# A change to a kernel

A Trainium2 kernel in raw Bass. Each change is traced through the code before it is run; then its result is given, and at the end why.

## The inputs

From the reference program:

~~~python
D_MODEL = 2048
BATCH = 1
SEQ = 256
DEPTH = 1
HEAD_DIM = 128
N_MIX_HEADS = D_MODEL // HEAD_DIM
A_HEADS = N_MIX_HEADS // 4
B_HEADS = (N_MIX_HEADS - A_HEADS) // 2
C_HEADS = N_MIX_HEADS - A_HEADS - B_HEADS
A_DK = HEAD_DIM
A_DV = HEAD_DIM
A_W = A_HEADS * A_DK
B_W = B_HEADS * HEAD_DIM
C_W = C_HEADS * HEAD_DIM
MIX_W = A_W + B_W + C_W
IN_SPLITS = [A_W, A_W, A_W, A_W, B_W, B_W, B_W, B_HEADS, C_W, C_W, C_W]
IN_COLS = sum(IN_SPLITS)
A_CHUNK = 64
B_Q_BLOCK = 128
C_BLOCK = 256
C_TOPK = 3
C_Q_BLOCK = 64
D_FF = 5632
CONV_W = 3
PLE_DIM = 256
EPS = 1e-6
TINY = 1e-30
NEG = -1e30
MIX_WIDTH = D_MODEL
ATTN_HEAD_DIM = 64
ATTN_WIDTH = MIX_WIDTH // 2
ATTN_HEADS = ATTN_WIDTH // ATTN_HEAD_DIM
DILATION_PATTERNS = ((128, 1), (512, 4), (2048, 16))
QBLK = 128
GLA_WIDTH = MIX_WIDTH - ATTN_WIDTH
GLA_HEADS = 4
GLA_KEY_WIDTH = GLA_WIDTH // 2
GLA_HEAD_DK = GLA_KEY_WIDTH // GLA_HEADS
GLA_HEAD_DV = GLA_WIDTH // GLA_HEADS
GLA_GATE_RANK = 16
GLA_GATE_TAU = 16.0
def setup_inputs(seed=0):
    out = dict(first_inputs(seed))
    for name, value in second_inputs(seed + 1).items():
        if name != "x":
            out[name + "_2"] = value
    return out
def setup_inputs(seed=0):
    import zlib
    import numpy as np
    out = dict(_drawn_inputs(seed))
    spreads = {}
    factors = {'attn_norm': 3.324,
     'fox_bf': 3.708,
     'hgrn_onorm': 7.82,
     'fox_qnorm': 8.0,
     'fox_knorm': 8.0,
     'moba_qnorm': 8.0,
     'moba_knorm': 8.0,
     'ffn_norm': 3.572,
     'conv_b': 8.0,
     'ple_norm': 200.0,
     'attn_norm_w_2': 4.369,
     'rel_bias_table_2': 13.458,
     'gla_gate_b_fwd_2': 6.519,
     'gla_gate_b_bwd_2': 6.834,
     'gla_norm_w_2': 22.958,
     'ffn_norm_w_2': 15.415,
     'final_norm_w_2': 22.344}
    for name, (base, spread) in spreads.items():
        noise = np.random.default_rng([zlib.crc32(name.encode()), seed]).standard_normal(out[name].shape)
        drawn = base * np.exp(spread * noise) if base else spread * noise
        out[name] = __import__('jax').numpy.asarray(drawn.astype(out[name].dtype))
    for name, factor in factors.items():
        out[name] = (out[name] * factor).astype(out[name].dtype)
    return out
~~~

## The kernel

This version passes the check below. Parts that the changes do not touch are left out, as marked.

~~~python
from contextlib import ExitStack
from math import log
import numpy as np
import concourse.bass as bass
from concourse import mybir
ALU = mybir.AluOpType
ACT = mybir.ActivationFunctionType
F32 = mybir.dt.float32
F32R = mybir.dt.float32r
I8 = mybir.dt.int8
AX_X = mybir.AxisListType.X
P = 128
T = 256
TB = T // P
D = 2048
KT = D // P
FF = 5632
W = 512
NG = FF // W
FT = W // P
EPS = 1e-6
NEG = -1e30
FAR = -1e34
LN_TINY = log(1e-30)
RAW = 4
SPL = 6
AHEAD = 5
HEADS_B = HEADS_C = 6
HEADS_2 = 16
LEVELS = (1, 2, 4, 8, 16, 32, 64)
GRP = 24
BUCKETS = 32
GRW = (1024 + 32) // 3
ZR = 7
ND = 2 * T - 1
# ... lines 36 to 46 left out
    masks = np.zeros((P, 15, P), np.float32)
    masks[:, 0] = i == j
    for n, size in enumerate(LEVELS):
# ... lines 50 to 64 left out
    def __init__(self, weight, col, width, kts, per=2, row0=0, source="x"):
        self.weight, self.col, self.width, self.kts, self.per = weight, col, width, kts, per
        self.row0, self.source = row0, source
        self.chunks = len(kts) // per
# ... lines 69 to 89 left out
def build(nc, g, out, const_f, const_m, hot):
# ... lines 91 to 94 left out
    def lay(panels):
        nonlocal n, q
        begin = n
        for p in panels:
            for j in range(p.chunks):
                straight[n] = (p, q, j)
                n += 1
            ends[n - 1] = q
            q += 1
        return begin, n
# ... lines 105 to 109 left out
    PLE, PLE_END = lay(ple)
    PLE_Q = straight[PLE][1]
    IN2, IN2_END = lay(second)
# ... lines 113 to 117 left out
    TOTAL = n
# ... lines 119 to 123 left out
    VEC_DMAS = 21
    bias_rows = nc.dram_tensor("bias_rows", [HEADS_2, 512], F32, kind="Internal").ap()
    with ExitStack() as ctx:
        def sb(name, shape, dt=F32, stack=ctx):
            return stack.enter_context(nc.sbuf_tensor(name, shape, dt))
        def sem(name):
            return ctx.enter_context(nc.semaphore(name))
        acc = ctx.enter_context(nc.psum_tensor("acc", [P, 4, 512], F32))
        mb = ctx.enter_context(nc.psum_tensor("mb", [P, 4, 512], F32))
# ... lines 133 to 140 left out
        masks = sb("masks", [P, 15, P], I8)
        NV = 5 * KT + 1 + 4 + 8 + 8
        vecs = sb("vecs", [P, NV])
        NORM = [vecs[:, KT * j:KT * (j + 1)] for j in range(5)]
# ... lines 145 to 192 left out
        with ExitStack() as s3:
            tail2 = sb("tail2", [P, TB, 32], F32, s3)
            reg2 = sb("reg2", [P, 12, 1024], F32, s3)
            Z = sb("Z", [P, ZR, 384], F32, s3)
# ... lines 197 to 243 left out
        ohi_ready, olo_ready = sem("ohi_ready"), sem("olo_ready")
        fin_in, fin_done, out_stored = sem("fin_in"), sem("fin_done"), sem("out_stored")
        act_link, dve_link, pool_link = sem("act_link"), sem("dve_link"), sem("pool_link")
        HG = dict(turn_q=8, turn_f=16, levels=22, forget=55, make_o=57)
        PREP1 = {4: 60, 5: 62, 7: 64, 8: 72, 10: 88, 11: 96, 13: 112, 14: 120}
        HEAD1 = [69, 72, 77, 80, 83, 86, 101, 104, 107, 125, 128, 131]
        b = IN2
        PREP2 = {7: b + 84, 8: b + 85, 10: b + 105, 11: b + 106}
        HEAD2 = [b + 87 + 2 * i for i in range(8)] + [b + 108 + 2 * i for i in range(8)]
        OSPLIT = {IN1_END - 8 + s: [s] for s in range(6)} | {OUT1 + 22: [6, 7]}
        OSPLIT |= {IN2_END - 4 + s: [4 + s] for s in range(4)} | {OUT2 + 1: [0, 1], OUT2 + 22: [2, 3]}
        OSPLIT_ORDER = [s for n in sorted(OSPLIT) for s in OSPLIT[n]]
        TAIL1, TAIL2 = FFN1 + 16 + (NG - 1) * GRP, FFN2 + 16 + (NG - 1) * GRP
        TURN = [(-2, 0, 0), (-1, 0, 1), (0, 0, 2), (2, 0, 3)]
# ... lines 258 to 260 left out
        TURN += [(OUT2 + 26, 4, 0), (OUT2 + 30, 4, 2), (FFN2, 4, 1), (FFN2 + 1, 4, 3)]
        LEVELS1 = [(0, hp, lv) for hp in range(2) for lv in range(8)]
        LEVELS2 = [(d, hp, lv) for d in range(2) for hp in range(2) for lv in range(8)]
        VEC = 11
        def level_slot(block, j):
            return HG["levels"] + 2 * j if block == 0 else IN2 + 26 + 3 * j // 2
        def split_slot(k):
            at = TURN[k][0]
            return at + (at >= 0 and at not in (0, 2, FFN1, PLE, IN2, FFN2, FFN2 + 1))
        def chunk_of(value, i):
            return value if i is None else i * GRP + value
        def grown(value, i, step):
            return value if i is None else i * step + value
        def wait_panel(eng, q):
            eng.wait_ge(panel_out[q % 2], q // 2 + 1)
        def wait_h(eng, i, d):
            if i == 0:
                eng.wait_ge(x_in[d], 16)
            elif i == 3:
                eng.wait_ge(ple_added, d + 1)
            else:
                wait_panel(eng, {1: OUT1_Q + 4, 2: FFN1_Q + 6 * NG - 4, 4: OUT2_Q + 4, 5: FFN2_Q + 6 * NG - 4}[i] + d)
        def turned_before(i, pair):
            at = [(j, d) for _, j, d in TURN].index((i, pair // 2))
            return 2 * at + pair % 2 + 1
        def norm_of(q):
            return 0 if q < OUT1_Q else 1 if q < PLE_Q else 2 if q < IN2_Q else 3 if q < OUT2_Q else 4
        def cut(buf, slot, per, width):
            return buf[:, slot, 0:per * width].rearrange("p (k n) -> p k n", k=per)
        def shape_of(n):
            if n in straight:
                return straight[n][0].per, straight[n][0].width
            return 2, W
        def panel_in(t, q):
            return acc[:, 2 * (q % 2) + t, :]
        def region(q):
            j = q if q < IN2_Q else q - IN2_Q
            if q < IN2_Q:
                r = a_reg[:, j, :] if j < 4 else bc_reg[:, j - 4, :]
            else:
                r = reg2[:, max(j - 1, 0), :]
            wide = 384 if q < IN2_Q and j >= 4 else W
            return r.rearrange("p (t n) -> p t n", t=TB), r.rearrange("p (k t) -> p k t", t=T), wide // P
        def o_turned_at(kt, block):
            if block == 0:
                if kt < 4:
                    return a_reg[:, 3, T * kt:T * kt + T]
                hh = kt - 4
                base = 3 * (1 - hh // 3) if hh < HEADS_B else 3 * (hh // 3)
                return bc_reg[:, base, T * (hh % 3):T * (hh % 3) + T]
            if kt >= 8:
                return reg2[:, 4 + (kt - 8) // 4, T * (kt % 4):T * (kt % 4) + T]
            return reg2[:, 6 + 3 * (kt // 4), T * (kt % 4):T * (kt % 4) + T]
        def head(u):
            if u < 12:
                base, s = 6 * (u // 6) + 3 * (u % 6 // 3), T * (u % 3)
                v = bc_reg[:, base + 2, :].rearrange("p (t n) -> p t n", t=TB)[:, :, P * (u % 3):P * (u % 3) + P]
                return bc_reg[:, base, s:s + T], bc_reg[:, base + 1, s:s + T], v, bc_reg[:, base, s:s + T], P
            e = u - 12
            base, s, lo = 6 + 3 * (e // 8), T * (e % 8 // 2), 64 * (e % 2)
            v = reg2[:, base + 2, :].rearrange("p (t n) -> p t n", t=TB)[:, :, 64 * (e % 8):64 * (e % 8) + 64]
            q = reg2[lo:lo + 64, base, s:s + T]
            return q, reg2[lo:lo + 64, base + 1, s:s + T], v, q, 64
        LOGITS = [((0, 128), (128, 256)), ((0, 256), (256, 256))]
        block = ctx.enter_context(nc.Block())
        @block.sync
        def _(sp):
            sp.dma_start(cf[:, :], const_f[:, 0:3 * P]).then_inc(const_in, 16)
            def load_x(d):
                sp.dma_start(h[:, :, W * d:W * d + W], x_d[:, :, W * d:W * d + W]).then_inc(x_in[d], 16)
            def load(n, base, i, src, per, width):
                if i is not None or base >= RAW:
                    sp.wait_ge(lo_ready, n - (RAW - 1))
                sp.dma_start(cut(raw, base % RAW, per, width),
                             src.rearrange("(k p) n -> p k n", p=P)).then_inc(raw_in[base % RAW], 16)
            def load_small():
                rows = []
# ... lines 338 to 345 left out
                for to, src in rows:
                    sp.dma_start(to, src.rearrange("a (k p) -> (a k) p", p=P)).then_inc(vec_in, 16)
                taps = g["conv_w"].rearrange("a c (f p) -> (a c f) p", p=P)
                sp.dma_start(stage[0:88, 1, :], taps[0:88, :]).then_inc(vec_in, 16)
                sp.dma_start(stage[0:44, 2, :], taps[88:132, :]).then_inc(vec_in, 16)
                sp.dma_start(stage[44:88, 2, :], g["conv_b"].rearrange("a (f p) -> (a f) p", p=P)).then_inc(vec_in, 16)
                sp.dma_start(fbias, g["fox_bf"].to_broadcast([P, HEADS_B])).then_inc(vec_in, 16)
                sp.dma_start(causal[:, :], const_f[:, 3 * P:3 * P + 384]).then_inc(vec_in, 16)
                sp.dma_start(alibi[:, :], const_f[:, 3 * P + 384:3 * P + 768]).then_inc(vec_in, 16)
# ... lines 355 to 358 left out
            def load_straight(a, z):
                for n in range(a, z):
                    p, _, j = straight[n]
                    rows = p.kts[j * p.per] * P
                    load(n, n, None, wd[p.weight][rows:rows + p.per * P, p.col:p.col + p.width], p.per, p.width)
# ... lines 364 to 402 left out
        def _(pool):
            links = [0]
            def link(ins):
                links[0] += 1
                ins.then_inc(pool_link, 1)
                pool.wait_ge(pool_link, links[0])
# ... lines 409 to 413 left out
            pool.memset(AT1[:, :, :, :], 0.0).then_inc(at_zero, 1)
            def inverse_root(to, sums, count, done):
                link(pool.tensor_scalar(to, sums, 1.0 / count, EPS, ALU.mult, ALU.add))
                pool.tensor_tensor(to, to, small[:, 0:1].to_broadcast([P, to.shape[1]]), ALU.pow).then_inc(done, 1)
            def norm(i):
                pool.wait_ge(squares_summed, i + 1)
                inverse_root(rstd[i], rstd[i], D, rstd_ready)
            def load_bias(e):
                pool.dma_start(Z[:, e % ZR, :], bass.AP(bias_rows.tensor, 512 * e, [[1, P], [1, 384]])).then_inc(z_in[e % ZR], 16)
# ... lines 423 to 444 left out
        def _(pe):
            def turn(out, in_):
                return pe.transpose(out, in_, ident)
            def multiply(n, base, i, per, width, kts, hi, lo, pair, first, last):
                pe.wait_ge(lo_ready, n + 1)
                wh, wl = cut(w_hi, base % SPL, per, width), cut(w_lo, base % SPL, per, width)
                for k in range(per):
                    for t in range(TB):
                        to = acc[:, 2 * pair + t, 0:width]
                        s = slice(P * t, P * t + P)
                        for m, (xx, ww) in enumerate(((hi, wh), (hi, wl), (lo, wh))):
                            mm = pe.matmul(to, xx[:, kts[k], s], ww[:, k, :], start=first and k == 0 and m == 0,
                                           stop=last and k == per - 1 and m == 2)
                mm.then_inc(mm_done, 1)
            def turn_h(k):
                _, i, d = TURN[k]
                wait_h(pe, i, d)
                if k >= 2:
                    pe.wait_ge(xlo_ready, 2 * (k - 1))
                for m in range(4):
                    for t in range(TB):
                        c = P * (4 * d + m)
                        mm = turn(mb[:, 2 * (k % 2) + m // 2, T * (m % 2) + P * t:T * (m % 2) + P * t + P],
                                  h[:, t, c:c + P])
                    if m % 2:
                        mm.then_inc(h_turned, 1)
            def turn_panel(src, banks, tiles, done):
                for k in range(tiles):
                    for t in range(TB):
                        at = T * k + P * t
                        mm = turn(mb[:, banks + at // 512, at % 512:at % 512 + P], src[:, t, P * k:P * k + P])
                mm.then_inc(done, 1)
            def pair_levels(block, j):
                steps = LEVELS1 if block == 0 else LEVELS2
                d, hp, lv = steps[j]
                k = j + (16 if block else 0)
                X = (X1 if block == 0 else X2)[:, k % 2, :].rearrange("p (h t) -> p h t", h=2)
                pe.wait_ge(x_out, k + 1)
                if j >= 2:
                    pe.wait_ge(pair_kept, (17 if block else 0) + j)
                for e in range(2):
                    if lv == 7:
                        ks, qs = (0, P) if d == 0 else (P, 0)
                        mm = pe.matmul(mb[:, k % 2, P * e:P * e + P], X[:, e, ks:ks + P], X[:, e, qs:qs + P],
                                       start=True, stop=True)
                    else:
                        for t in range(TB):
                            s = slice(P * t, P * t + P)
                            mm = pe.matmul(mb[:, k % 2, 256 * e + P * t:256 * e + P * t + P], X[:, e, s], X[:, e, s],
                                           start=True, stop=True)
                mm.then_inc(pair_made, 1)
            def diagonal(block):
                q, k = (a_reg[:, 0, :], a_reg[:, 1, :]) if block == 0 else (reg2[:, 0, :], reg2[:, 1, :])
                for e in range(4):
                    for t in range(TB):
                        s = slice(T * e + P * t, T * e + P * t + P)
                        to = mb[:, 2 + e // 2, 256 * (e % 2) + P * t:256 * (e % 2) + P * t + P]
                        for again in range(block + 1):
                            mm = pe.matmul(to, k[:, s], q[:, s], start=again == 0, stop=again == block)
                mm.then_inc(pair_made, 1)
            def make_o(block):
                AT = AT1 if block == 0 else AT2
                dv = P if block == 0 else T
                pe.wait_ge(pair_kept, 17 if block == 0 else 50)
                for t in range(TB):
                    for e in range(4):
                        to = mb[:, t, P * e:P * e + P] if block == 0 else mb[:, 2 * t + e // 2, T * (e % 2):T * (e % 2) + T]
                        srcs = [s for s in range(TB) if block == 1 or s <= t]
                        for s in srcs:
                            if block == 0:
                                v = a_reg[:, 2, :].rearrange("p (t n) -> p t n", t=TB)[:, s, P * e:P * e + P]
                            else:
                                v = reg2[:, 2 + e // 2, :].rearrange("p (t n) -> p t n", t=TB)[:, s, T * (e % 2):T * (e % 2) + T]
                            mm = pe.matmul(to, AT[:, e, s, P * t:P * t + P], v, start=s == srcs[0], stop=s == srcs[-1])
                mm.then_inc(o_made, 1)
            def scores(u):
                q, k, _, _, rows = head(u)
                to = mb[:, u % 2, :]
                if u >= 2:
                    pe.wait_ge(logits_out, u - 1)
                fox = u < HEADS_B
                fh = (u + 3) % HEADS_B
                second = u >= 12
                for t, (c, keys) in enumerate(LOGITS[second]):
                    mm = pe.matmul(to[:, c:c + keys], q[:, P * t:P * t + P], k[:, 0:keys], start=True, stop=not fox)
                    if fox:
                        for s in range(t + 1):
                            row = nlf[:, s, fh:fh + 1].to_broadcast([P, P])
                            if s < t:
                                pe.matmul(to[:, c + P:c + 2 * P], row, ones, start=False, stop=False)
                            mm = pe.matmul(to[:, c + P * s:c + P * s + P], row, upto, start=False, stop=s == t)
                return mm
            def turn_probs(u):
                second = u >= 12
                L = (L2 if second else L1)[:, u % 2, :]
                pe.wait_ge(probs_out, u + 1)
                if u >= 2:
                    pe.wait_ge(head_out, u - 1)
                to = mb[:, 2 + u % 2, :]
                if second:
                    spots = [(0, 0), (P, T), (T, P), (T + P, T + P)]
                else:
                    spots = [(0, 0), (P, P), (2 * P, T)]
                for src, dst in spots:
                    mm = turn(to[:, dst:dst + P], L[:, src:src + P])
                mm.then_inc(probs_turned, 1)
            def head_values(u):
                _, _, v, _, rows = head(u)
                second = u >= 12
                WT = (WT2 if second else WT1)[:, u % 2, :]
                lo = 64 * (u % 2) if second else 0
                to = mb[lo:lo + rows, 2 + u % 2, :]
                pe.wait_ge(probs_kept, u + 1)
                pe.matmul(to[:, 0:T], v[:, 0, :], WT[:, 0:T], start=True, stop=False)
                if second:
                    mm = pe.matmul(to[:, 0:T], v[:, 1, :], WT[:, T:2 * T], start=False, stop=True)
                else:
                    mm = pe.matmul(to[:, P:T], v[:, 1, :], WT[:, T:T + P], start=False, stop=True)
                mm.then_inc(head_made, 1)
            def head_steps(n, slots, u0):
                for i, s in enumerate(slots):
# ... lines 566 to 578 left out
                        if u == 20:
                            pe.wait_ge(prep_out, 12)
                        scores(u).then_inc(scores_made, 1)
                    if n == s + 2:
                        turn_probs(u)
                    if n == s + 3:
                        head_values(u)
            def beside(n):
                if n == VEC:
                    pe.wait_ge(vec_in, 16 * VEC_DMAS)
                    pe.wait_ge(dq_out, 1)
                    for k, (s, rows) in enumerate(((0, NV), (1, 88), (2, 88))):
                        mm = pe.transpose(mb[:, 0, P * k:P * k + rows], stage[0:rows, s, :], ident[0:rows, 0:rows])
                    mm.then_inc(vec_turned, 1)
                    pe.matmul(mb[0:HEADS_2, 1, :], table[:, :], hot_sb[:, :], start=True, stop=True).then_inc(rows_made, 1)
                if n == HG["forget"] + 3:
                    pe.wait_ge(forget_out, 1)
                    pe.matmul(mb[:, 3, 0:6], upto, lf[:, 0, :], start=True, stop=True)
                    pe.matmul(mb[:, 3, 6:12], ones, lf[:, 0, :], start=True, stop=False)
                    pe.matmul(mb[:, 3, 6:12], upto, lf[:, 1, :], start=False, stop=True).then_inc(fcum_made, 1)
                if n == HG["turn_q"]:
                    wait_panel(pe, 0)
                    turn_panel(region(0)[0], 0, 4, dq_turned)
                if n == HG["turn_f"]:
                    wait_panel(pe, 1)
                    turn_panel(region(1)[0], 2, 4, dk_turned)
                if n == HG["levels"] - 1:
                    pe.wait_ge(dk_out, 1)
                    pe.wait_ge(rows_out, 1)
                    diagonal(0)
                for j in range(len(LEVELS1)):
                    if n == level_slot(0, j) + 2:
                        pair_levels(0, j)
                if n == HG["make_o"]:
                    make_o(0)
                if n == HG["make_o"] + 4:
                    pe.wait_ge(o_scaled, 1)
                    pe.wait_ge(fcum_out, 1)
# ... lines 617 to 626 left out
                if n == IN2 + 16:
                    wait_panel(pe, IN2_Q + 1)
                    pe.wait_ge(dq_out, 2)
                    for d in range(2):
                        for t in range(TB):
                            mm = turn(mb[0:16, 0, T * d + P * t:T * d + P * t + P], tail2[:, t, 16 * d:16 * d + 16])
                    mm.then_inc(lr_turned, 1)
                if n == IN2 + 18:
                    pe.wait_ge(lr_out, 1)
                    pe.wait_ge(gate_w_in, 32)
                    for d in range(2):
                        for e in range(4):
                            mm = pe.matmul(mb[:, 2 * d + e // 2, T * (e % 2):T * (e % 2) + T],
                                           gate_w[:, d, P * e:P * e + P], lr_t[:, d, :], start=True, stop=True)
                    mm.then_inc(gates_made, 1)
                if n == IN2 + 8:
                    wait_panel(pe, IN2_Q)
                    turn_panel(region(IN2_Q)[0], 0, 4, dq_turned)
                if n == IN2 + 24:
                    wait_panel(pe, IN2_Q + 2)
                    pe.wait_ge(gates_out, 2)
                    turn_panel(region(IN2_Q + 2)[0], 2, 4, dk_turned)
                if n == IN2 + 25:
                    pe.wait_ge(dk_out, 2)
                    pe.wait_ge(dq_out, 2)
                    diagonal(1)
                for j in range(len(LEVELS2)):
                    if n == level_slot(1, j) + 2:
                        pair_levels(1, j)
                if n == IN2 + 77:
                    make_o(1)
                if n == IN2 + 82:
                    pe.wait_ge(o_scaled, 3)
                    src = reg2[:, 0:2, :].rearrange("p r n -> p (r n)").rearrange("p (t n) -> p t n", t=TB)
                    turn_panel(src, 0, 8, o_turned)
                for j, (panel, s) in enumerate(PREP2.items()):
                    if n == s:
                        pe.wait_ge(panel_out[(IN2_Q + panel) % 2], (IN2_Q + panel) // 2 + 1)
# ... lines 665 to 668 left out
                        turn_panel(region(IN2_Q + panel)[0], 2 * (j % 2), 4, prep_turned)
                head_steps(n, HEAD2, 12)
                for k, (at, _, _) in enumerate(TURN):
                    if n == at:
# ... lines 673 to 749 left out
        def _(act):
            links = [0]
            def link(ins):
                links[0] += 1
                ins.then_inc(act_link, 1)
                act.wait_ge(act_link, links[0])
            def split_hi(n, base, i, per, width):
                act.wait_ge(raw_in[base % RAW], grown(16 * (base // RAW + 1), i, 16 * GRP // RAW))
                if i is not None or base >= SPL:
                    act.wait_ge(mm_done, n - (SPL - 1))
                act.activation(cut(w_hi, base % SPL, per, width), cut(raw, base % RAW, per, width),
                               ACT.Copy).then_inc(hi_ready, 1)
            def copy_panel(q, to, func=ACT.Copy, scaled=True, rest=None):
                width = to.shape[2]
                if scaled:
                    act.wait_ge(rstd_ready, norm_of(q) + 1)
                for t in range(TB):
                    scale = rstd[norm_of(q)][:, t:t + 1] if scaled else 1.0
                    ins = act.activation(to[:, t, :], panel_in(t, q)[:, 0:width], func, scale=scale)
                    if rest is not None:
                        ins = act.activation(rest[:, t, :], panel_in(t, q)[:, width:width + rest.shape[2]], func,
                                             scale=scale)
                ins.then_inc(panel_out[q % 2], 1)
            squares = [0]
            def square(i, d):
                wait_h(act, i, d)
                for t in range(TB):
                    if squares[0]:
                        act.wait_ge(squares_out, squares[0])
                    act.activation(junk[:, :], h[:, t, W * d:W * d + W], ACT.Square,
                                   accum_out=sums[:, i % 2, t, d:d + 1]).then_inc(squares_out, 1)
                    squares[0] += 1
# ... lines 782 to 794 left out
            def square_o(block):
                act.wait_ge(pair_made, 17 if block == 0 else 50)
                dv, o_psum = (P, mb[:, 0:2, :]) if block == 0 else (T, mb[:, :, :])
                o_flat = o_psum.rearrange("p a n -> p (a n)")
                X = (X1 if block == 0 else X2)[:, :, :].rearrange("p a n -> p (a n)")
                for g8 in range(8):
                    if g8 >= 4 and dv == T:
                        act.wait_ge(osq_out, 8 + g8 - 3)
                    act.activation(X[:, dv * g8 % 1024:dv * g8 % 1024 + dv], o_flat[:, dv * g8:dv * g8 + dv], ACT.Square,
                                   accum_out=hsq[:, g8:g8 + 1]).then_inc(osq_out, 1)
            def gate_part(x, k, log):
                act.wait_ge(exp_abs if log else neg_abs, k + 1)
                if log:
                    act.activation(x, x, ACT.Ln, bias=1.0).then_inc(log1p_out, 1)
                else:
                    act.activation(x, x, ACT.Exp, scale=1.0 if k else -1.0).then_inc(exp_abs, 1)
            def level_exp(blk, j):
                k = j + 16 * blk
                X = (X1 if blk == 0 else X2)[:, k % 2, :]
                act.wait_ge(expo_out, k + 1)
                act.activation(X, X, ACT.Exp).then_inc(exp_out, 1)
            def head_steps(n, slots, u0):
                for i, s in enumerate(slots):
                    u = u0 + i
                    second = u >= 12
                    L = (L2 if second else L1)[:, u % 2, :]
                    WT = (WT2 if second else WT1)[:, u % 2, :]
# ... lines 822 to 825 left out
                            ins = act.activation(L[:, c:c + keys], L[:, c:c + keys], ACT.Exp,
                                                 bias=negmax[:, at:at + 1], accum_out=rowsum[:, at:at + 1])
                        ins.then_inc(exps_out, 1)
                    if n == s + 3:
                        act.wait_ge(probs_turned, u + 1)
                        if u >= 2:
                            act.wait_ge(head_made, u - 1)
                        width = 512 if second else 384
                        act.activation(WT[:, 0:width], mb[:, 2 + u % 2, 0:width], ACT.Copy).then_inc(probs_kept, 1)
                    if n == s + 4:
                        _, _, _, o, rows = head(u)
                        lo = 64 * (u % 2) if second else 0
                        act.wait_ge(head_made, u + 1)
                        act.activation(o, mb[lo:lo + rows, 2 + u % 2, 0:T], ACT.Copy).then_inc(head_out, 1)
            def beside(n):
# ... lines 841 to 922 left out
                if n == IN2 + 23:
                    for d in range(2):
                        gate_part(gate_abs[d], d + 1, True)
                if n == IN2 + 9:
                    act.wait_ge(dq_turned, 2)
                    act.activation(reg2[:, 0, :], mb[:, 0:2, :].rearrange("p a n -> p (a n)"), ACT.Copy,
                                   scale=float(P) ** -0.5).then_inc(dq_out, 1)
                if n == IN2 + 25:
                    act.wait_ge(dk_turned, 2)
                    act.activation(reg2[:, 1, :], mb[:, 2:4, :].rearrange("p a n -> p (a n)"), ACT.Copy).then_inc(dk_out, 1)
                for j in range(len(LEVELS2)):
# ... lines 934 to 936 left out
                    wait_panel(act, IN2_Q + 6)
                    wait_panel(act, IN2_Q + 5)
                    act.activation(gr, gr, ACT.Silu).then_inc(og_out, 1)
                if n == IN2 + 78:
                    act.wait_ge(o_made, 2)
                    act.activation(reg2[:, 0:2, :].rearrange("p a n -> p (a n)"), mb[:, :, :].rearrange("p a n -> p (a n)"),
                                   ACT.Copy).then_inc(o_out, 1)
                if n == IN2 + 79:
                    square_o(1)
                if n == IN2 + 83:
                    act.wait_ge(o_turned, 2)
                    for kt in range(8):
                        ins = act.activation(o_turned_at(8 + kt, 1), mb[:, kt // 2, T * (kt % 2):T * (kt % 2) + T], ACT.Copy,
                                             scale=gla_gain[:, kt:kt + 1])
                    ins.then_inc(o_kept, 1)
                for j, (panel, s) in enumerate(PREP2.items()):
                    if n == s + 1:
                        act.wait_ge(prep_turned, 8 + j + 1)
                        src = mb[:, 2 * (j % 2):2 * (j % 2) + 2, :].rearrange("p a n -> p (a n)")
                        act.activation(reg2[:, panel - 1, :], src, ACT.Copy,
                                       scale=64.0 ** -0.5 if j % 2 == 0 else 1.0).then_inc(prep_out, 1)
                head_steps(n, HEAD2, 12)
# ... lines 959 to 983 left out
                if n == FFN2:
                    act.dma_start(fin_g[:, :], g["final_norm_w_2"].rearrange("(a d) -> a d", a=1)
                                  .to_broadcast([P, D])).then_inc(fin_in, 16)
                if TAIL2 < n and (n - TAIL2) % 2 == 0:
                    square(5, (n - TAIL2) // 2 - 1)
# ... lines 989 to 994 left out
            def split_ahead(n):
                m = n + AHEAD
                if m < TOTAL:
                    per, width = shape_of(m)
                    split_hi(m, m, None, per, width)
            def straight_part(a, z):
                for n in range(a, z):
                    split_ahead(n)
                    beside(n)
            def ffn_part(which, base, base_q):
                groups = NG * which
                norm_no = 1 if which == 0 else 4
                def group(i, first, last):
# ... lines 1008 to 1012 left out
                    def split_hidden(n):
                        act.wait_ge(mm_done, n)
                        if which == 0:
                            act.wait_ge(prod_done, NG if last else grown(1, i, 1))
                            src = cv[:, :, :].rearrange("p a n -> p (a n)")
                        else:
                            act.wait_ge(up_turned, groups + NG if last else grown(groups + 1, i, 1))
                            src = mb[:, 0:2, :].rearrange("p a n -> p (a n)")
                        act.activation(h_hi[:, :, :].rearrange("p a n -> p (a n)"), src, ACT.Copy).then_inc(hhi_ready, 1)
                    if last:
                        split_hidden(at + 16)
# ... lines 1024 to 1087 left out
        def _(dve):
            links = [0]
            def link(ins):
                links[0] += 1
                ins.then_inc(dve_link, 1)
                dve.wait_ge(dve_link, links[0])
            def split_lo(n, base, i, per, width):
                dve.wait_ge(hi_ready, n + 1)
                dve.tensor_tensor(cut(w_lo, base % SPL, per, width), cut(raw, base % RAW, per, width),
                                  cut(w_hi, base % SPL, per, width).bitcast(F32), ALU.subtract).then_inc(lo_ready, 1)
            def add_panel(q, col):
                for t in range(TB):
                    to = h[:, t, col:col + W]
                    ins = dve.tensor_tensor(to, panel_in(t, q), to, ALU.add)
                return ins
            def sum_squares(i):
                dve.wait_ge(squares_out, 4 * TB * (i + 1))
                dve.tensor_reduce(rstd[i], sums[:, i % 2, :, :], AX_X, ALU.add).then_inc(squares_summed, 1)
            def turned_lo(k):
                _, i, d = TURN[k]
                for pair in range(2):
                    dve.wait_ge(xhi_ready, 2 * k + pair + 1)
                    for m in (2 * pair, 2 * pair + 1):
                        kt = 4 * d + m
                        ins = dve.scalar_tensor_tensor(x_lo[:, kt, :], mb[:, 2 * (k % 2) + m // 2, T * (m % 2):T * (m % 2) + T],
                                                       NORM[i][:, kt:kt + 1], x_hi[:, kt, :].bitcast(F32),
                                                       ALU.mult, ALU.subtract)
                    ins.then_inc(xlo_ready, 1)
                if i and k % 4 == 3:
                    sum_squares(i)
            def level_parts(blk, j):
                d, hp, lv = (LEVELS1 if blk == 0 else LEVELS2)[j]
                k = j + 16 * blk
                B = (B1 if blk == 0 else (BF2, BB2)[d])[:, 512 * hp:512 * hp + 512]
                X = (X1 if blk == 0 else X2)[:, k % 2, :]
                return d, hp, lv, k, B, X
# ... lines 1124 to 1146 left out
                def whole(c):
                    return r[:, :, c, e0:e0 + 1].to_broadcast([P, 2, 64])
# ... lines 1149 to 1153 left out
            def level_mult(blk, j):
                d, hp, lv, k, B, X = level_parts(blk, j)
                size = LEVELS[lv] if lv < 7 else P
                q, kk = (a_reg[:, 0, :], a_reg[:, 1, :]) if blk == 0 else (reg2[:, 0, :], reg2[:, 1, :])
                x = X.rearrange("p (b s l) -> p b s l", s=2, l=size)
                dve.wait_ge(exp_out, k + 1)
                for half, src in ((d, kk), (1 - d, q)):
                    s = src[:, 512 * hp:512 * hp + 512].rearrange("p (b s l) -> p b s l", s=2, l=size)
                    ins = dve.tensor_tensor(x[:, :, half, :], x[:, :, half, :], s[:, :, half, :], ALU.mult)
                ins.then_inc(x_out, 1)
            def level_keep(blk, j):
                d, hp, lv, k, _, _ = level_parts(blk, j)
                A = (AT1 if blk == 0 else AT2)[:, :, :, :].rearrange("p h s (a l) -> p h (s a) l", l=P)
                dve.wait_ge(pair_made, (17 if blk else 0) + 1 + j + 1)
                dve.wait_ge(pair_kept, (17 if blk else 0) + 1 + j)
                if lv == 7:
                    dve.tensor_copy(A[:, 2 * hp:2 * hp + 2, 1 + d, :], mb[:, k % 2, 0:256].rearrange("p (h l) -> p h l", h=2))\
                        .then_inc(pair_kept, 1)
                    return
                for e in range(2):
                    ins = dve.copy_predicated(A[:, 2 * hp + e, 0:4:3, :],
                                              masks[:, 1 + 7 * d + lv:2 + 7 * d + lv, :].to_broadcast([P, 2, P]),
                                              mb[:, k % 2, 256 * e:256 * e + 256].rearrange("p (b l) -> p b l", b=2))
                ins.then_inc(pair_kept, 1)
            def diagonal_keep(blk):
                A = (AT1 if blk == 0 else AT2)[:, :, :, :].rearrange("p h s (a l) -> p h (s a) l", l=P)
                dve.wait_ge(pair_made, (17 if blk else 0) + 1)
                dve.wait_ge(at_zero, blk + 1)
                for e in range(4):
                    ins = dve.copy_predicated(A[:, e, 0:4:3, :], masks[:, 0:1, :].to_broadcast([P, 2, P]),
                                              mb[:, 2 + e // 2, 256 * (e % 2):256 * (e % 2) + 256].rearrange("p (b l) -> p b l", b=2))
                ins.then_inc(pair_kept, 1)
            def scan(B, src, back):
                for e in range(4):
                    a, z = B[:, T * e:T * e + T], src[:, T * e:T * e + T]
                    if back:
                        a, z = a[:, ::-1], z[:, ::-1]
                    ins = dve.tensor_tensor_scan(a, scanm[:, :], z, 0.0, ALU.mult, ALU.add)
                ins.then_inc(decay_out, 1)
            def head_steps(n, slots, u0):
                for i, s in enumerate(slots):
                    u = u0 + i
                    second = u >= 12
                    L = (L2 if second else L1)[:, u % 2, :]
                    if n == s + 1:
                        S = mb[:, u % 2, :]
# ... lines 1200 to 1216 left out
                        for t, (c, keys) in enumerate(LOGITS[second]):
                            at = 2 * (u % 2) + t
                            ins = dve.tensor_reduce(negmax[:, at:at + 1], L[:, c:c + keys], AX_X, ALU.max, negate=True)
                        ins.then_inc(logits_out, 1)
                    if n == s + 2:
                        dve.wait_ge(exps_out, u + 1)
                        at = 2 * (u % 2)
                        link(dve.reciprocal(rowinv[:, at:at + 2], rowsum[:, at:at + 2]))
# ... lines 1225 to 1228 left out
            def beside(n):
# ... lines 1230 to 1245 left out
                if n == HG["turn_f"] + 4:
# ... lines 1247 to 1254 left out
                    scan(B1, LG1, False)
                if n == HG["levels"]:
                    dve.wait_ge(decay_out, 1)
                if n == HG["levels"]:
                    diagonal_keep(0)
                for j in range(len(LEVELS1)):
                    if n == level_slot(0, j):
# ... lines 1262 to 1264 left out
                    if n == level_slot(0, j) + 3:
                        level_keep(0, j)
                if n == HG["make_o"] + 3:
                    dve.wait_ge(orstd, 1)
                    dve.wait_ge(o_out, 1)
# ... lines 1270 to 1287 left out
                if n in (IN2 + 20, IN2 + 21):
                    d = n - IN2 - 20
                    B = (BF2, BB2)[d][:, :]
                    dve.wait_ge(gates_out, d + 1)
                    dve.scalar_tensor_tensor(gate_abs[d], B, -1.0, B, ALU.mult, ALU.min).then_inc(neg_abs, 1)
                if n in (IN2 + 24, IN2 + 25):
                    d = n - IN2 - 24
                    B, X = (BF2, BB2)[d][:, :], gate_abs[d]
# ... lines 1296 to 1298 left out
                    scan((BF2, BB2)[d], X, d == 1)
                if n == IN2 + 26:
                    dve.wait_ge(decay_out, 3)
                    diagonal_keep(1)
                for j in range(len(LEVELS2)):
                    if n == level_slot(1, j):
                        level_expo(1, j)
                    if n == level_slot(1, j) + 1:
                        level_mult(1, j)
                    if n == level_slot(1, j) + 3:
                        level_keep(1, j)
                if n in (IN2 + 80, IN2 + 81):
                    dve.wait_ge(orstd, 2)
                    dve.wait_ge(o_out, 2)
                    dve.wait_ge(og_out, 2)
                    t = n - IN2 - 80
                    for e in range(4):
                        o = reg2[:, t, T * e:T * e + T]
                        ins = dve.scalar_tensor_tensor(o, o, hrs[:, 4 * t + e:4 * t + e + 1], gr[:, t, T * e:T * e + T],
                                                       ALU.mult, ALU.mult)
                    ins.then_inc(o_scaled, 1)
                head_steps(n, HEAD2, 12)
                if n in OSPLIT:
                    blk = n >= IN2
# ... lines 1323 to 1350 left out
            def split_ahead(n):
                m = n + AHEAD
                if m < TOTAL:
                    per, width = shape_of(m)
                    split_lo(m, m, None, per, width)
            def straight_part(a, z):
                for n in range(a, z):
                    split_ahead(n)
                    beside(n)
# ... lines 1360 to 1368 left out
                    def split_hidden():
                        dve.wait_ge(hhi_ready, groups + NG if last else grown(groups + 1, i, 1))
                        src = (cv[:, :, :] if which == 0 else mb[:, 0:2, :]).rearrange("p a n -> p (a n)")
                        dve.tensor_tensor(h_lo[:, :, :].rearrange("p a n -> p (a n)"), src,
                                          h_hi[:, :, :].rearrange("p a n -> p (a n)").bitcast(F32), ALU.subtract)\
                            .then_inc(hlo_ready, 1)
# ... lines 1375 to 1437 left out
NAMES = ["x", "p", "attn_norm", "w_in", "fox_bf", "lb_logits", "hgrn_onorm", "fox_qnorm", "fox_knorm",
# ... lines 1439 to 1442 left out
def kernel(**inputs):
# ... lines 1444 to 1447 left out
    def give(name, a):
        arrays[name] = a
        return nc.dram_tensor(name, a.shape, mybir.dt.from_np(a.dtype), kind="ExternalInput").ap()
    for name in NAMES:
        aps[name] = give(f"in_{name}", np.ascontiguousarray(inputs[name]))
    cf, masks, hot = shape_constants()
    consts = [give("const_f", cf), give("const_m", masks), give("const_hot", hot)]
    out = nc.dram_tensor("out", (1, T, D), F32, kind="ExternalOutput").ap()
# ... lines 1456 to 1459 left out
~~~

## The check

Each version is built for the chip and then run in the instruction-level simulator with its race detector on. The run must end, and the outputs must be finite and agree with the reference within bounds. A version can fail by a data race, a semaphore race, a deadlock, NaN or inf, wrong values, a read of memory that it has not written, or a refusal by the build. The simulator fills memory that was never written with NaN and refuses most reads of bytes that still belong to an earlier tile. The race detector takes semaphore waits and drains, with what follows from them, as order. Queue order serves between TensorE's matmuls and transposes, except in the row-tile case below; on another engine it does not order a compute instruction's write after an earlier compute instruction's read, whatever the distance. It also counts as data races, when nothing orders them, two engines on one PSUM bank and 32-partition quadrant, reads included; two matmuls from different row tiles of one tiling mode into one bank and quadrant; and two Pool instructions in which different Q7 cores both read or both write the same 16 partitions, the cores being counted from each operand's start partition. A wait on an engine's compute instruction covers its earlier compute instructions. Most reads of SBUF or PSUM bytes last written under another tensor's name are refused, padding included.

## Change 1, to the kernel above

~~~diff
--- before.py
+++ after.py
@@ -244,12 +244,12 @@
         ohi_ready, olo_ready = sem("ohi_ready"), sem("olo_ready")
         fin_in, fin_done, out_stored = sem("fin_in"), sem("fin_done"), sem("out_stored")
         act_link, dve_link, pool_link = sem("act_link"), sem("dve_link"), sem("pool_link")
-        HG = dict(turn_q=8, turn_f=16, levels=22, forget=55, make_o=57)
+        HG = dict(turn_q=9, turn_f=17, levels=23, forget=55, make_o=57)
         PREP1 = {4: 60, 5: 62, 7: 64, 8: 72, 10: 88, 11: 96, 13: 112, 14: 120}
         HEAD1 = [69, 72, 77, 80, 83, 86, 101, 104, 107, 125, 128, 131]
         b = IN2
-        PREP2 = {7: b + 84, 8: b + 85, 10: b + 105, 11: b + 106}
-        HEAD2 = [b + 87 + 2 * i for i in range(8)] + [b + 108 + 2 * i for i in range(8)]
+        PREP2 = {7: b + 80, 8: b + 81, 10: b + 103, 11: b + 104}
+        HEAD2 = [b + 83 + 2 * i for i in range(8)] + [b + 106 + 2 * i for i in range(8)]
         OSPLIT = {IN1_END - 8 + s: [s] for s in range(6)} | {OUT1 + 22: [6, 7]}
         OSPLIT |= {IN2_END - 4 + s: [4 + s] for s in range(4)} | {OUT2 + 1: [0, 1], OUT2 + 22: [2, 3]}
         OSPLIT_ORDER = [s for n in sorted(OSPLIT) for s in OSPLIT[n]]
@@ -263,7 +263,7 @@
         LEVELS2 = [(d, hp, lv) for d in range(2) for hp in range(2) for lv in range(8)]
         VEC = 11
         def level_slot(block, j):
-            return HG["levels"] + 2 * j if block == 0 else IN2 + 26 + 3 * j // 2
+            return HG["levels"] + 2 * j if block == 0 else IN2 + 26 + 11 * j // 8
         def split_slot(k):
             at = TURN[k][0]
             return at + (at >= 0 and at not in (0, 2, FFN1, PLE, IN2, FFN2, FFN2 + 1))
@@ -488,10 +488,12 @@
                         mm = pe.matmul(mb[:, k % 2, P * e:P * e + P], X[:, e, ks:ks + P], X[:, e, qs:qs + P],
                                        start=True, stop=True)
                     else:
+                        size = LEVELS[lv]
+                        xq = X[:, e, :].rearrange("p (t b s l) -> p t b s l", t=TB, s=2, l=size)
                         for t in range(TB):
-                            s = slice(P * t, P * t + P)
-                            mm = pe.matmul(mb[:, k % 2, 256 * e + P * t:256 * e + P * t + P], X[:, e, s], X[:, e, s],
-                                           start=True, stop=True)
+                            c = P * e + 64 * t
+                            to = mb[:, k % 2, c:c + 64].rearrange("p (b l) -> p b l", l=size)
+                            mm = pe.matmul(to, X[:, e, P * t:P * t + P], xq[:, t, :, 1 - d, :], start=True, stop=True)
                 mm.then_inc(pair_made, 1)
             def diagonal(block):
                 q, k = (a_reg[:, 0, :], a_reg[:, 1, :]) if block == 0 else (reg2[:, 0, :], reg2[:, 1, :])
@@ -579,9 +581,9 @@
                         if u == 20:
                             pe.wait_ge(prep_out, 12)
                         scores(u).then_inc(scores_made, 1)
-                    if n == s + 2:
+                    if n == s + 3:
                         turn_probs(u)
-                    if n == s + 3:
+                    if n == s + 4:
                         head_values(u)
             def beside(n):
                 if n == VEC:
@@ -602,7 +604,7 @@
                 if n == HG["turn_f"]:
                     wait_panel(pe, 1)
                     turn_panel(region(1)[0], 2, 4, dk_turned)
-                if n == HG["levels"] - 1:
+                if n == HG["levels"]:
                     pe.wait_ge(dk_out, 1)
                     pe.wait_ge(rows_out, 1)
                     diagonal(0)
@@ -639,23 +641,23 @@
                             mm = pe.matmul(mb[:, 2 * d + e // 2, T * (e % 2):T * (e % 2) + T],
                                            gate_w[:, d, P * e:P * e + P], lr_t[:, d, :], start=True, stop=True)
                     mm.then_inc(gates_made, 1)
-                if n == IN2 + 8:
+                if n == IN2 + 9:
                     wait_panel(pe, IN2_Q)
                     turn_panel(region(IN2_Q)[0], 0, 4, dq_turned)
-                if n == IN2 + 24:
+                if n == IN2 + 25:
                     wait_panel(pe, IN2_Q + 2)
                     pe.wait_ge(gates_out, 2)
                     turn_panel(region(IN2_Q + 2)[0], 2, 4, dk_turned)
-                if n == IN2 + 25:
+                if n == IN2 + 26:
                     pe.wait_ge(dk_out, 2)
                     pe.wait_ge(dq_out, 2)
                     diagonal(1)
                 for j in range(len(LEVELS2)):
                     if n == level_slot(1, j) + 2:
                         pair_levels(1, j)
-                if n == IN2 + 77:
+                if n == IN2 + 73:
                     make_o(1)
-                if n == IN2 + 82:
+                if n == IN2 + 74:
                     pe.wait_ge(o_scaled, 3)
                     src = reg2[:, 0:2, :].rearrange("p r n -> p (r n)").rearrange("p (t n) -> p t n", t=TB)
                     turn_panel(src, 0, 8, o_turned)
@@ -826,13 +828,13 @@
                             ins = act.activation(L[:, c:c + keys], L[:, c:c + keys], ACT.Exp,
                                                  bias=negmax[:, at:at + 1], accum_out=rowsum[:, at:at + 1])
                         ins.then_inc(exps_out, 1)
-                    if n == s + 3:
+                    if n == s + 4:
                         act.wait_ge(probs_turned, u + 1)
                         if u >= 2:
                             act.wait_ge(head_made, u - 1)
                         width = 512 if second else 384
                         act.activation(WT[:, 0:width], mb[:, 2 + u % 2, 0:width], ACT.Copy).then_inc(probs_kept, 1)
-                    if n == s + 4:
+                    if n == s + 5:
                         _, _, _, o, rows = head(u)
                         lo = 64 * (u % 2) if second else 0
                         act.wait_ge(head_made, u + 1)
@@ -923,11 +925,11 @@
                 if n == IN2 + 23:
                     for d in range(2):
                         gate_part(gate_abs[d], d + 1, True)
-                if n == IN2 + 9:
+                if n == IN2 + 10:
                     act.wait_ge(dq_turned, 2)
                     act.activation(reg2[:, 0, :], mb[:, 0:2, :].rearrange("p a n -> p (a n)"), ACT.Copy,
                                    scale=float(P) ** -0.5).then_inc(dq_out, 1)
-                if n == IN2 + 25:
+                if n == IN2 + 26:
                     act.wait_ge(dk_turned, 2)
                     act.activation(reg2[:, 1, :], mb[:, 2:4, :].rearrange("p a n -> p (a n)"), ACT.Copy).then_inc(dk_out, 1)
                 for j in range(len(LEVELS2)):
@@ -937,13 +939,13 @@
                     wait_panel(act, IN2_Q + 6)
                     wait_panel(act, IN2_Q + 5)
                     act.activation(gr, gr, ACT.Silu).then_inc(og_out, 1)
-                if n == IN2 + 78:
+                if n == IN2 + 74:
                     act.wait_ge(o_made, 2)
                     act.activation(reg2[:, 0:2, :].rearrange("p a n -> p (a n)"), mb[:, :, :].rearrange("p a n -> p (a n)"),
                                    ACT.Copy).then_inc(o_out, 1)
-                if n == IN2 + 79:
+                if n == IN2 + 75:
                     square_o(1)
-                if n == IN2 + 83:
+                if n == IN2 + 75:
                     act.wait_ge(o_turned, 2)
                     for kt in range(8):
                         ins = act.activation(o_turned_at(8 + kt, 1), mb[:, kt // 2, T * (kt % 2):T * (kt % 2) + T], ACT.Copy,
@@ -1170,10 +1172,12 @@
                     dve.tensor_copy(A[:, 2 * hp:2 * hp + 2, 1 + d, :], mb[:, k % 2, 0:256].rearrange("p (h l) -> p h l", h=2))\
                         .then_inc(pair_kept, 1)
                     return
+                size = LEVELS[lv]
+                mask = masks[:, 1 + 7 * d + lv, :].rearrange("p (b s l) -> p b s l", s=2, l=size)[:, :, 1 - d, :]
                 for e in range(2):
-                    ins = dve.copy_predicated(A[:, 2 * hp + e, 0:4:3, :],
-                                              masks[:, 1 + 7 * d + lv:2 + 7 * d + lv, :].to_broadcast([P, 2, P]),
-                                              mb[:, k % 2, 256 * e:256 * e + 256].rearrange("p (b l) -> p b l", b=2))
+                    to = A[:, 2 * hp + e, 0:4:3, :].rearrange("p t (b s l) -> p t b s l", s=2, l=size)[:, :, :, 1 - d, :]
+                    src = mb[:, k % 2, P * e:P * e + P].rearrange("p (t b l) -> p t b l", t=TB, l=size)
+                    ins = dve.copy_predicated(to, mask.unsqueeze(1).to_broadcast([P, TB, 64 // size, size]), src)
                 ins.then_inc(pair_kept, 1)
             def diagonal_keep(blk):
                 A = (AT1 if blk == 0 else AT2)[:, :, :, :].rearrange("p h s (a l) -> p h (s a) l", l=P)
@@ -1218,7 +1222,7 @@
                             at = 2 * (u % 2) + t
                             ins = dve.tensor_reduce(negmax[:, at:at + 1], L[:, c:c + keys], AX_X, ALU.max, negate=True)
                         ins.then_inc(logits_out, 1)
-                    if n == s + 2:
+                    if n == s + 3:
                         dve.wait_ge(exps_out, u + 1)
                         at = 2 * (u % 2)
                         link(dve.reciprocal(rowinv[:, at:at + 2], rowsum[:, at:at + 2]))
@@ -1255,7 +1259,7 @@
                     scan(B1, LG1, False)
                 if n == HG["levels"]:
                     dve.wait_ge(decay_out, 1)
-                if n == HG["levels"]:
+                if n == HG["levels"] + 1:
                     diagonal_keep(0)
                 for j in range(len(LEVELS1)):
                     if n == level_slot(0, j):
@@ -1299,6 +1303,7 @@
                     scan((BF2, BB2)[d], X, d == 1)
                 if n == IN2 + 26:
                     dve.wait_ge(decay_out, 3)
+                if n == IN2 + 27:
                     diagonal_keep(1)
                 for j in range(len(LEVELS2)):
                     if n == level_slot(1, j):
@@ -1307,11 +1312,11 @@
                         level_mult(1, j)
                     if n == level_slot(1, j) + 3:
                         level_keep(1, j)
-                if n in (IN2 + 80, IN2 + 81):
+                if n in (IN2 + 76, IN2 + 77):
                     dve.wait_ge(orstd, 2)
                     dve.wait_ge(o_out, 2)
                     dve.wait_ge(og_out, 2)
-                    t = n - IN2 - 80
+                    t = n - IN2 - 76
                     for e in range(4):
                         o = reg2[:, t, T * e:T * e + T]
                         ins = dve.scalar_tensor_tensor(o, o, hrs[:, 4 * t + e:4 * t + e + 1], gr[:, t, T * e:T * e + T],
~~~

### Trace

1. The diff, hunk by hunk.
- `HG`: turn_q 8→9, turn_f 16→17, levels 22→23; forget and make_o stay. PREP2 moves to b+80, 81, 103, 104. HEAD2 starts at b+83 and b+106.
- `level_slot(1, j)`: `3 * j // 2` becomes `11 * j // 8`.
- `pair_levels`: for lv < 7 the moving operand is half of X (64 columns), and the output is 64 columns at `P * e + 64 * t` of `mb[:, k % 2]`.
- PE `head_steps`: turn_probs at s+3, head_values at s+4.
- PE: diagonal(0) at levels; dq turn at IN2+9; dk turn at IN2+25; diagonal(1) at IN2+26; make_o(1) at IN2+73; the o turn at IN2+74 (was 82).
- ACT: probs_kept at s+4; head_out at s+5; dq_out at IN2+10; dk_out at IN2+26; o_out at IN2+74; square_o(1) at IN2+75; the o_kept copy at IN2+75 (was 83).
- `level_keep`: compact mask, source and destination. DVE reciprocal at s+3, diagonal_keep one slot later, o_scaled at IN2+76 and 77.

2. The `HG` move. `level_slot(0, 15)` = 23+30 = 53, so pair_levels is at 55 and level_keep at 56. make_o(0) at 57 waits `pair_kept` 17, which is one diagonal plus 16 levels. PE diagonal(0) is at 23, DVE diagonal_keep at 24, before level_keep(0) at 26. VEC at 11 waits `dq_out` 1; the ACT line that makes it is left out. The printed slots stay in order.

3. Block 1 slots. 11j//8 gives 0, 1, 2, 4, 5, 6, 8, ..., 42. j=0 is at +26, pair at +28, keep at +29. j=2 is at +28, and its pair at +30 waits `pair_kept` 17+2 = 19, reached by diagonal (18) and level 0 (19) at DVE +29. The middle j=16 is at +48, keep at +51; j=18 is at +50, pair at +52. The last, j=31, is at +68, pair at +70, keep at +71, giving 17+1+32 = 50. make_o(1) at +73 waits 50. The ring of two banks is therefore guarded by `pe.wait_ge(pair_kept, (17 if block else 0) + j)`. Reuse of X depends on level_expo, which is left out.

4. Do the compact matmul and copy agree? For size 1, d=0: `xq` is [P, 2, 64, 2, 1], the slice `[:, t, :, 1, :]` is [P, 64, 1], and the output is 64 columns viewed [P, 64, 1]. For size 64 they are [P, 1, 64]. `level_mult` puts q into half 1-d, which is the half now streamed. The stationary side still has 128 columns, so 128 output partitions. level_keep reads `P * e` to `P * e + P` as (t b l), the order just written, and its destination takes half 1-d of the two diagonal blocks. e=0 fills columns 0–127, e=1 fills 128–255. VectorE may take one PSUM input, as the Trainium skill's PSUM page allows, and the mask is in SBUF. That the dropped half of the mask is zero rests on shape_constants, which is left out.

5. The diagonal of block 1: PE dk turn +25, ACT dk_out +26, PE diagonal +26 waiting `dk_out` 2, DVE diagonal_keep +27 waiting `pair_made` 18. Level 0 is multiplied at DVE +27, paired at PE +28. The chain runs forward only.

6. Head slots. PE turn_probs(u) at s+3, ACT probs_kept at s+4 waiting `probs_turned` u+1, PE head_values at s+4 waiting `probs_kept` u+1, ACT head_out at s+5 waiting `head_made` u+1. Each wait points to an earlier place on the other queue. Prep panels of the first block also use mb; their lines (617 to 626, 566 to 578) are left out, so a bank meeting at 72 with u=0 cannot be settled from the printed text.

7. The o chain was 77, 78, 79, 80/81, 82, 83. Most moved by 4, but the turn went from 82 to 74 and the copy from 83 to 75. Does the PE turn at +74 still come late enough? It does `pe.wait_ge(o_scaled, 3)`. Block 0's value is 1 (PE waits `o_scaled, 1` there), and block 1 adds one at DVE +76 and one at +77. So PE at +74 needs DVE's `beside(IN2+77)`.

8. What does DVE need to get there? Its `straight_part` runs `split_ahead(n)` and then `beside(n)`. At n = IN2+77, m = n + AHEAD = IN2+82, and `split_lo` does `dve.wait_ge(hi_ready, n + 1)`, that is IN2+83. IN2+82 is below TOTAL, since HEAD2 alone has slots to IN2+120. Already at n = IN2+76, before the first o_scaled, DVE needs `hi_ready` IN2+82.

9. Who raises `hi_ready` to IN2+82? ACT, with `split_hi(IN2+81)`, in its `split_ahead(IN2+76)`. ACT first has to leave `beside(IN2+75)`. There it now runs `square_o(1)` and then `act.wait_ge(o_turned, 2)`. At that point its last split was m = IN2+80, so `hi_ready` is at most IN2+81.

10. Can `o_turned` reach 2 otherwise? Block 1's `turn_panel(src, 0, 8, o_turned)` follows the o_scaled wait of step 7 on PE's queue, and the 1 belongs to block 0. The circle closes: ACT at +75 waits for PE +74; PE waits for `o_scaled` 3; DVE at +76 waits for `hi_ready` IN2+82; ACT makes that only at +76.

11. A second circle stands without ACT's wait: `split_hi(IN2+82)` waits `mm_done` ≥ IN2+77, so multiplies through IN2+76 must have ended, while PE stands at beside(IN2+74). Whichever side of beside the multiply of +74 falls on, +75 and +76 lie behind it. No timing escapes. In the old placement PE waited at +82 for DVE +81, needing `split_hi(IN2+86)` and `mm_done` IN2+81, all behind PE; ACT waited at +83. Those slots had the slack that is now gone.

12. Remaining places: PREP2 at +80 and HEAD2 at +83 lie after the stop and are not reached. The first head group would end at 97+5 = +102, before the prep at +103.

13. Weighing. The cycle of ACT, PE and DVE around IN2+74 to +77 is certain on every schedule and rests on printed lines only. The possible bank meeting in the first block's head slots hangs on left-out lines and is ranked below. The forecast is that the run stops in the second layer's input projection, with ACT on `o_turned`, PE on `o_scaled` and DVE on `hi_ready`.

Verdict before the run: it deadlocks (chance of passing: 2 in 100).

### Result

The version deadlocked.

~~~text
DeadlockException: Deadlock detected!
simulate(): machine quiescent with 49 timeline(s) still parked — deadlock:
  core 0 I-10127: parked on SemWait { wait: SyncWait { sync_type: semaphore, id: 171, ant_name: Some("o_turned"), wait_mode: sem_ge_imm, wait_value: Some(2), wait_reg: None }, receive_overhead_ns: 8 }
  core 0 I-12518: parked on SemWait { wait: SyncWait { sync_type: semaphore, id: 104, ant_name: Some("hi_ready"), wait_mode: sem_ge_imm, wait_value: Some(542), wait_reg: None }, receive_overhead_ns: 7 }
  core 0 I-1261: parked on SemWait { wait: SyncWait { sync_type: semaphore, id: 184, ant_name: Some("logits_out"), wait_mode: sem_ge_imm, wait_value: Some(13), wait_reg: None }, receive_overhead_ns: 8 }
[cut]
~~~

## Trying a fix

Steps 9 and 10 found it: `o_turned` 2 is ACT's wait at +75, `hi_ready` 542 DVE's (likely IN2+82). `logits_out` 13 is likely Pool's bias load; PE's entry is cut. Turn and copy must follow `o_scaled` at +76/+77: moving them by four, to +78/+79, restores slack.

~~~diff
--- before.py
+++ after.py
@@ -658,5 +658,5 @@
                 if n == IN2 + 73:
                     make_o(1)
-                if n == IN2 + 74:
+                if n == IN2 + 78:
                     pe.wait_ge(o_scaled, 3)
                     src = reg2[:, 0:2, :].rearrange("p r n -> p (r n)").rearrange("p (t n) -> p t n", t=TB)
@@ -946,5 +946,5 @@
                 if n == IN2 + 75:
                     square_o(1)
-                if n == IN2 + 75:
+                if n == IN2 + 79:
                     act.wait_ge(o_turned, 2)
                     for kt in range(8):
~~~

DVE at +77 needs `hi_ready` IN2+83, which ACT supplies at +77 once `mm_done` reaches IN2+77; PE now reaches that before its wait at +78. ACT's copy at +79 still precedes the prep turns at +80 and +81, so the old spacing returns. The later head slots of the second layer have not yet run, and a bank race or a wrong value there, or a wrong value in the first layer, could still show. A pass is likely. Chance of passing: 85 in 100.

The patched version passed the check.

The pass confirms that the turn at +78 and the copy at +79 break the cycle, and that the remaining slots hold in the check; the patched version was not run on a chip. It cures the fault and adds no wait. It gives up four of the eight slots by which the change had moved these two steps and keeps the rest of the change. Neither hunk was run alone. That Pool's bias load holds the `logits_out` wait rests on left-out lines.

## Why change 1 failed

The rule comes from the code: a wait is met only if its increments do not lie behind it, directly or through other waits, on the in-order queues. Before the change, the turn and the copy stood at +82 and +83, after DVE's `o_scaled` at +80 and +81.

A chip would hang too (not run): the Trainium skill's page "Debugging Trainium Hangs" names an unsatisfiable set of semaphore waits as a usual cause.

The trace in hindsight. The forecast was right. Steps 8 to 10 decided it. Step 11 adds why moving ACT's copy alone would not do; that was not run. Step 6 is wrong in one point: `head_values` at s+4 waits for the `probs_kept` that ACT makes in the same slot, not at an earlier place; ACT's ring wait there asks only for the multiplies through s+3, so no cycle follows. Steps 3, 4 and 6 left doubts on left-out lines: `level_expo`, the mask halves and the first block's bank meeting. The patched version left those places as they were and passed, so the check found no fault there. PE's own `straight_part` is not printed, but step 11 covers both orders.

To carry over. When a step that waits is moved on an in-order queue, compare its slot with that of the producer's last needed increment, and count every other wait that the producer must pass first, here the split-ahead and multiply-ring waits.
